# A change to a kernel

A Trainium2 kernel in Tile. Each change is traced through the code before it is run; then its result is given, and at the end why.

## The inputs

From the reference program:

~~~python
D_MODEL = 1024
BATCH = 1
SEQ = 512
DEPTH = 2
CHUNK = 64
Q_BLOCK = 128
EPS = 1e-6
MLA_HEADS = 6
MLA_Q_RANK = 256
MLA_KV_RANK = 128
MLA_NOPE = 64
MLA_ROPE = 32
MLA_V = 64
ROPE_THETA = 10000.0
DIFF_HEADS = 6
DIFF_QK = 32
DIFF_V = 2 * DIFF_QK
CH_HEADS = 4
CH_HD = 64
CH_LEFT = 8
CH_BAND = (CH_LEFT + 1) * CHUNK
REL_MAX = 256
N_REL = REL_MAX + CHUNK
MLA_WIDTH = MLA_HEADS * MLA_V
DIFF_WIDTH = DIFF_HEADS * DIFF_V
CH_WIDTH = CH_HEADS * CH_HD
MIX_WIDTH = MLA_WIDTH + DIFF_WIDTH + CH_WIDTH
IN_MLA = MLA_Q_RANK + MLA_KV_RANK + MLA_ROPE
IN_DIFF = 2 * DIFF_HEADS * 2 * DIFF_QK + DIFF_HEADS * DIFF_V
IN_CH = 3 * CH_WIDTH
IN_WIDTH = IN_MLA + IN_DIFF + IN_CH
D_FF = 2816
CONV_W = 3
DEPTH_2 = 1
N_HEADS_ATTN = 8
HEAD_DIM = 64
D_ATTN = N_HEADS_ATTN * HEAD_DIM
D_SSM = D_MODEL // 2
SSM_GROUP = 16
N_SSM_GROUPS = D_SSM // SSM_GROUP
SSM_STATE = 64
DT_MIN = 1e-3
DT_MAX = 1e-1
N_EXPERT_GROUPS = 4
EXPERTS_PER_GROUP = 8
TOP_K = 2
D_EXPERT = D_MODEL // 4
def setup_inputs(seed=0):
    out = dict(first_inputs(seed))
    for name, value in second_inputs(seed + 1).items():
        if name != "x":
            out[name + "_2"] = value
    return out
def setup_inputs(seed=0):
    import zlib
    import numpy as np
    out = dict(_drawn_inputs(seed))
    spreads = {}
    factors = {'mla_q_norm': 3.001,
     'mla_kv_norm': 2.957,
     'diff_norm': 3.172,
     'mla_out_norm': 2.887,
     'chunk_out_norm': 4.49,
     'norm_mix_g_2': 2.827,
     'q_norm_g_2': 7.855,
     'k_norm_g_2': 5.667,
     'ssm_A_re_2': 64.0,
     'ssm_B_im_2': 2.765,
     'ssm_C_re_2': 2.673,
     'b_router_group_2': 29.057,
     'b_router_expert_2': 8.0,
     'ssm_C_im_2': 2.835,
     'norm_ffn_g_2': 3.905}
    for name, (base, spread) in spreads.items():
        noise = np.random.default_rng([zlib.crc32(name.encode()), seed]).standard_normal(out[name].shape)
        drawn = base * np.exp(spread * noise) if base else spread * noise
        out[name] = __import__('jax').numpy.asarray(drawn.astype(out[name].dtype))
    for name, factor in factors.items():
        out[name] = (out[name] * factor).astype(out[name].dtype)
    return out
~~~

## The kernel

This version passes the check below. Parts that the changes do not touch are left out, as marked.

~~~python
import math
from contextlib import ExitStack
import numpy as np
import concourse.bass as bass
import concourse.tile as tile
from concourse import mybir
F32 = mybir.dt.float32
F32R = mybir.dt.float32r
BF16 = mybir.dt.bfloat16
I32 = mybir.dt.int32
AF = mybir.ActivationFunctionType
OP = mybir.AluOpType
AX = mybir.AxisListType
PSUM = bass.MemoryType.PSUM
DRAM = bass.MemoryType.DRAM
S = 512
D = 1024
KD = 8
EPS = 1e-6
# ... lines 20 to 23 left out
QOFF = [0, 128, 384, 768]
QW = 1280
# ... lines 26 to 40 left out
    _C[_n] = (_o, _w)
    _o += _w
NALL = _o
CAP = 96
NEX = 4
# ... lines 46 to 52 stand in the diff
    def put(name, a):
        o, w = _C[name]
        c[:, o:o + w] = a
    put("ident", np.eye(128))
    put("ones", 1.0)
    put("mchunk", np.where((i[None, :] // 64) <= (i[:, None] // 64), 0.0, NEG))
# ... lines 59 to 80 left out
def _moe_constants():
    c = np.zeros((128, NMC), np.float32)
    i = np.arange(128)
    def put(name, a):
        o, w = _M[name]
        c[:, o:o + w] = a
# ... lines 87 to 91 left out
    put("te", np.tile(np.arange(32), NEX))
# ... lines 93 to 101 left out
def _mtiles(w, cols):
    k = w.shape[0] // 128
    n = len(cols) // 128
    a = w[:, np.asarray(cols)]
    return np.ascontiguousarray(a.reshape(k, 128, n, 128).transpose(2, 1, 0, 3)).reshape(n, 128, k * 128)
# ... lines 107 to 112 left out
def _host(inp):
# ... lines 114 to 118 left out
    wp, wu, wo1, wo2, wfi, wfo, sp, tb = [], [], [], [], [], [], [], []
    jj = np.clip(r(128)[:, None] - r(512)[None, :] + 384, -63, 256) + 63
    swap = np.concatenate([r(16, 32), r(16)])
    for l in range(LAYERS):
# ... lines 123 to 134 left out
        for p in range(3):
            part = []
            for h in (2 * p, 2 * p + 1):
                part.append(_mtiles(uq, np.concatenate([96 * h + r(96), 96 * h + 64 + swap]))[0])
            for h in (2 * p, 2 * p + 1):
                part.append(_mtiles(ukv, 128 * h + r(128))[0])
# ... lines 141 to 148 stand in the diff
        cw = f["ffn_conv_w"][l][:, ug].reshape(3, 44, 128).transpose(2, 1, 0).reshape(128, 132)
        sp.append(np.concatenate([
            _cols(f["attn_norm"][l]), _cols(f["mla_q_norm"][l]), _cols(f["mla_kv_norm"][l]),
            _cols(f["diff_norm"][l]), _cols(f["mla_out_norm"][l]), _cols(f["chunk_out_norm"][l]),
            _cols(f["ffn_norm"][l]), cw, _cols(f["ffn_conv_b"][l][ug])], 1))
        tb.append(f["chunk_rel_bias"][l][:, jj])
# ... lines 155 to 168 left out
    a["wo"] = _mtiles(f["w_out_2"][0], r(D))
# ... lines 170 to 184 left out
    a["br"] = np.concatenate([f["b_router_group_2"][0], f["b_router_expert_2"][0]]).reshape(1, 36)
    a["gffn"] = f["norm_ffn_g_2"].reshape(1, D)
    gu = np.concatenate([f["w_expert_gate_2"][0], f["w_expert_up_2"][0]], 2).reshape(32, 2, 4, 128, 512)
    dn = f["w_expert_down_2"][0].reshape(32, 1, 2, 128, 1024)
    a["we"] = np.concatenate([gu.transpose(0, 1, 3, 2, 4).reshape(32, 2, 128, 2048),
                              dn.transpose(0, 1, 3, 2, 4).reshape(32, 1, 128, 2048)], 1)
# ... lines 191 to 197 stand in the diff
        self.stop, self.dbg = stop, dbg
        self.n = 0
    def T(self, pool, shape, dt, tag):
        self.n += 1
        return pool.tile(shape, dt, tag=tag, name=f"{tag}_{self.n}", bufs=BUFS.get(tag))
    def run(self):
        nc, tc = self.nc, self.tc
        with ExitStack() as c:
            e = c.enter_context
            self.cp = e(tc.tile_pool(name="cp", bufs=1))
            self.dr = e(tc.tile_pool(name="dr", bufs=2, space=DRAM))
            self.pacc = e(tc.tile_pool(name="pacc", bufs=3, space=PSUM))
            self.ps = e(tc.tile_pool(name="ps", bufs=2, space=PSUM))
            self.pt = e(tc.tile_pool(name="pt", bufs=2, space=PSUM))
            self.po = e(tc.tile_pool(name="po", bufs=1, space=PSUM))
            self.smp = e(tc.tile_pool(name="smp", bufs=6))
            self.late = ExitStack()
            with ExitStack() as c2:
                e = c2.enter_context
                self.wfp = e(tc.tile_pool(name="wfp", bufs=3))
                self.wsp = e(tc.tile_pool(name="wsp", bufs=2))
                self.xp = e(tc.tile_pool(name="xp", bufs=2))
# ... lines 220 to 226 stand in the diff
                self.mixer()
            with self.late:
                self.moe()
    def psum(self, pool, tag, shape=(128, 512)):
        return self.T(pool, list(shape), F32, tag)
    def split(self, hi, lo, src, scale=None):
        nc = self.nc
        if scale is None:
            nc.scalar.activation(hi, src, AF.Copy)
            nc.vector.tensor_tensor(lo, src, hi.bitcast(F32), op=OP.subtract)
        else:
            nc.scalar.activation(hi, src, AF.Copy, scale=scale)
            nc.vector.scalar_tensor_tensor(lo, src, scale, hi.bitcast(F32), op0=OP.mult, op1=OP.subtract)
    def mm3(self, out, lh, rh, start, stop):
        mm = self.nc.tensor.matmul
        mm(out, lh[0], rh[0], start=start, stop=False)
        mm(out, lh[0], rh[1], start=False, stop=False)
        self.last_mm = mm(out, lh[1], rh[0], start=False, stop=stop).ins
    def weights(self, src):
        nc = self.nc
        n = src.shape[-1]
        w = self.T(self.wfp, [128, 1024], F32, "w")[:, :n]
        nc.sync.dma_start(w, src)
        hi = self.T(self.wsp, [128, 1024], F32R, "wh")[:, :n]
        lo = self.T(self.wsp, [128, 1024], F32R, "wl")[:, :n]
        self.split(hi, lo, w)
        return hi, lo
    def proj(self, w, o, h, acc, first=True, last=True):
        n = len(h)
        for k in range(n):
            c = slice(o + 128 * k, o + 128 * k + 128)
            self.mm3(acc, (w[0][:, c], w[1][:, c]), h[k], first and k == 0, last and k == n - 1)
    def newton(self, v, n):
        nc = self.nc
        yi = self.T(self.smp, [128, 8], I32, "nyi")[:, :n]
        nc.vector.tensor_scalar(yi, v.bitcast(I32), -0.5, 1597463007.0, op0=OP.mult, op1=OP.add)
        y = yi.bitcast(F32)
        for _ in range(3):
            a = self.T(self.smp, [128, 8], F32, "na")[:, :n]
            nc.vector.tensor_tensor(a, y, y, op=OP.mult)
            nc.vector.scalar_tensor_tensor(a, a, -0.5, v, op0=OP.mult, op1=OP.mult)
            y2 = self.T(self.smp, [128, 8], F32, "ny")[:, :n]
            nc.vector.scalar_tensor_tensor(y2, a, 1.5, y, op0=OP.add, op1=OP.mult)
            y = y2
        return y
    def tok_sums(self, sqs, rhs, n):
        pt = self.psum(self.pt, "t")
        for t in range(4):
            for i, sq in enumerate(sqs):
                self.nc.tensor.matmul(pt[:, n * t:n * t + n], sq[:, 128 * t:128 * t + 128], rhs,
                                      start=i == 0, stop=i == len(sqs) - 1)
        return pt[:, :4 * n]
    def rstd(self, sqs, width, scale=None):
        nc = self.nc
        pt = self.tok_sums(sqs, self.c("ones")[:, 0:1], 1)
        v = self.T(self.smp, [128, 8], F32, "nv")[:, :4]
        nc.vector.tensor_scalar(v, pt, 1.0 / width, EPS, op0=OP.mult, op1=OP.add)
        y = self.newton(v, 4)
        if scale is not None:
            y2 = self.T(self.smp, [128, 8], F32, "ny")[:, :4]
            nc.vector.tensor_scalar(y2, y, scale, None, op0=OP.mult)
            y = y2
        return y
    def bcast(self, y):
        pt = self.psum(self.pt, "t")
# ... lines 292 to 295 left out
    def bcast_sb(self, y, tag="R"):
        pt = self.bcast(y)
        r = self.T(self.rp, [128, 512], F32, tag)
        self.nc.scalar.copy(r, pt)
        return r
    def c(self, name):
        o, w = _C[name]
        if o >= NCST:
            return self.cst2[:, o - NCST:o - NCST + w]
        return self.cst[:, o:o + w]
    def setup(self):
        nc, A, cp = self.nc, self.A, self.cp
# ... lines 308 to 313 left out
        nc.vector.tensor_copy(self.identb, self.c("ident"))
        self.mchunk = self.T(cp, [128, 128], BF16, "mchunk")
        nc.vector.tensor_copy(self.mchunk, self.c("mchunk"))
        self.mcausal = self.T(cp, [128, 128], BF16, "mcausal")
        nc.vector.tensor_copy(self.mcausal, self.c("mcausal"))
        self.CS = self.T(cp, [128, 512], F32, "CS")
        self.Bd = self.T(self.dr, [6, 128, QW], F32, "Bd")
    def tables(self):
        nc, A, cp = self.nc, self.A, self.cp
        with self.tc.tile_pool(name="st", bufs=1) as st:
# ... lines 324 to 332 left out
            R = slice(64, 128)
# ... lines 334 to 343 left out
            nc.scalar.activation(self.CS[R], ang[R], AF.Sin, scale=self.c("sgn")[R])
            dist = self.T(st, [128, QW], F32, "dist")
            for t in range(4):
                n = 128 * (t + 1)
                nc.scalar.activation(dist[:, QOFF[t]:QOFF[t] + n], pf[:, :n], AF.Abs, bias=posq[:, t:t + 1])
            for h in range(6):
# ... lines 350 to 366 stand in the diff
        for bits in (2, 9, 17, None):
            if bits is None:
                p = float(np.float32(rest))
            else:
                p = math.floor(rest * 2.0 ** bits) / 2.0 ** bits
# ... lines 372 to 374 left out
        nc, A = self.nc, self.A
        self.xd = [A["xT"][m] for m in range(KD)]
        self.hn = []
# ... lines 378 to 381 left out
    def h_tile(self, x, m, gain):
# ... lines 383 to 386 left out
        else:
            sq = self.T(self.xp, [128, 512], F32, "sq")
            nc.scalar.activation(sq, x, AF.Square)
            nc.vector.tensor_tensor(self.sqacc, self.sqacc, sq, op=OP.add)
        hi = self.T(self.hb, [128, 512], F32R, "hb")
        lo = self.T(self.hb, [128, 512], F32R, "hb")
        self.split(hi, lo, x, scale=gain)
        self.hn.append((hi, lo))
    def x_new(self, x, m, gain, xd):
        self.nc.sync.dma_start(xd, x)
        self.h_tile(x, m, gain)
# ... lines 398 to 405 stand in the diff
            bank = self.psum(self.pt, "t")
            w = 0
            for kt, off in g:
                for qt in range(kt, 4):
                    c = off + 128 * (qt - kt)
                    nc.tensor.transpose(bank[:, c:c + 128], E[:, QOFF[qt] + 128 * kt:QOFF[qt] + 128 * kt + 128], self.c("ident"))
                    w = max(w, c + 128)
            hi = self.T(self.ap, [128, 512], F32R, "PT")
            lo = self.T(self.ap, [128, 512], F32R, "PT")
            self.split(hi[:, :w], lo[:, :w], bank[:, :w])
# ... lines 416 to 449 stand in the diff
            score(qt, sp[:, :n])
            nc.tensor.matmul(sp[:, n - 128:n], self.identb, mask, start=False, stop=True)
            e = E[:, QOFF[qt]:QOFF[qt] + n]
            mx = self.T(self.smp, [128, 1], F32, "mx")
            if bias is None:
                nc.vector.reduce_max(mx, sp[:, :n], axis=AX.X, negate=True)
                nc.scalar.activation(e, sp[:, :n], AF.Exp, bias=mx, accum_out=sm[:, qt:qt + 1])
            else:
# ... lines 458 to 486 stand in the diff
            self.tables()
# ... lines 488 to 495 stand in the diff
            e = c.enter_context
            self.hp = e(tc.tile_pool(name=f"hid{l}", bufs=40))
            self.fp = e(tc.tile_pool(name=f"ffn{l}", bufs=3))
            self.ffn(l)
    def attention(self, l):
        nc, tc, A, sp = self.nc, self.tc, self.A, self.sp
        h = self.hn
# ... lines 503 to 510 stand in the diff
        nc.gpsimd.dma_start(lamt, A["lam"][l].to_broadcast([128, 128]))
        lv = lamt.rearrange("p (a b c) -> p a b c", a=2, b=2)
        lp = self.T(self.smp, [128, 2, 32], F32, "lp")
        nc.vector.tensor_tensor(lp, lv[:, :, 0, :], lv[:, :, 1, :], op=OP.mult)
        ls = self.T(self.smp, [128, 2], F32, "ls")
        nc.vector.reduce_sum(ls, lp, axis=AX.X)
        le = self.T(self.smp, [128, 2], F32, "le")
        nc.scalar.activation(le, ls, AF.Exp)
        lam = self.T(self.smp, [128, 1], F32, "lam")
        lam_init = 0.8 - 0.6 * math.exp(-0.3 * l)
        nc.vector.tensor_tensor(lam, le[:, 0:1], le[:, 1:2], op=OP.subtract)
        nc.vector.tensor_scalar(lam, lam, lam_init, None, op0=OP.add)
        def gain(name, i):
            return sp[:, SP1[name] + i:SP1[name] + i + 1]
        def mtile(i):
            w = self.weights(wsrc[i])
            acc = self.psum(self.pacc, "acc")
            self.proj(w, 0, h, acc)
            return acc
        def latent(ids, name, width, scale=None):
            hl, sqs = [], []
            for j, i in enumerate(ids):
                acc = mtile(i)
                raw = TF()
                nc.vector.tensor_tensor(raw, acc, R, op=OP.mult)
                sq = self.T(self.xp, [128, 512], F32, "sq")
                nc.scalar.activation(sq, raw, AF.Square)
                sqs.append(sq)
                a, b = QK(), QK()
# ... lines 540 to 545 stand in the diff
        RQ = self.T(self.rp, [128, 512], F32, "RQ")
        nc.scalar.copy(RQ[0:64], pt[0:64])
        nc.vector.tensor_tensor(RQ[64:128], pt[64:128], self.CS[64:128], op=OP.mult)
        Rkv = self.bcast_sb(rkv, "Rkv")
        acc = mtile(3)
        kt = TF()
        U = slice(64, 128)
        nc.vector.tensor_tensor(kt[U], acc[U], R[U], op=OP.mult)
        nc.vector.tensor_tensor(kt[U], kt[U], self.CS[U], op=OP.mult)
        kr = TF()
        nc.vector.tensor_tensor(kr[64:96], kt[64:96], kt[96:128], op=OP.add)
# ... lines 557 to 577 stand in the diff
                acc = self.psum(self.pacc, "acc")
                self.proj(w, 256 * hd, cq, acc)
                t = TF()
                nc.vector.tensor_tensor(t, acc, RQ, op=OP.mult)
                q = (QK(), QK())
                self.split(q[0], q[1], t)
                qs.append(q)
                acc = self.psum(self.pacc, "acc")
                self.proj(w, 512 + 128 * hd, ckv, acc)
                t = TF()
                nc.vector.tensor_tensor(t, acc, Rkv, op=OP.mult)
                k = (QK(), QK())
                self.split(k[0][0:64], k[1][0:64], t[0:64])
                for i, s in enumerate((krh, krl)):
                    nc.sync.dma_start(k[i][U].bitcast(F32), s[U].bitcast(F32))
# ... lines 593 to 599 stand in the diff
                    n = 128 * (qt + 1)
# ... lines 601 to 641 stand in the diff
                    nc.sync.dma_start(k0[gr].bitcast(F32), dk[0, rows, :])
                    nc.sync.dma_start(k1[gr].bitcast(F32), dk[1, rows, :])
                TB = self.T(self.ap, [128, QW], F32, "B")[:, :512]
                nc.sync.dma_start(TB, A["tb"][l, 2 * p + hd])
                nc.scalar.activation(TB, TB, AF.Copy, scale=8.0)
                def score(qt, out, q=q, k0=k0, k1=k1):
                    c = slice(128 * qt, 128 * qt + 128)
# ... lines 649 to 732 stand in the diff
        R = self.bcast_sb(self.rstd([self.sqacc], D))
        hid = []
        def branch(i):
            w = self.weights(A["wfi"][l, i])
            acc = self.psum(self.pacc, "acc")
# ... lines 738 to 748 left out
        for i in range(KF):
# ... lines 750 to 754 left out
            hi = self.T(pool, [128, 512], F32R, tag)
            lo = self.T(pool, [128, 512], F32R, tag)
# ... lines 757 to 766 left out
        self.hn = []
        xold = self.xd
        self.xd = self.xdram()
        for m in range(KD):
# ... lines 771 to 774 left out
            xo = self.T(self.xp, [128, 512], F32, "xs")
# ... lines 776 to 778 left out
            if not last:
                self.x_new(xn, m, self.sp[:, SP1["attn"] + m:SP1["attn"] + m + 1], self.xd[m])
            else:
                self.last_x(xn, m)
    def last_x(self, xn, m):
        nc = self.nc
# ... lines 785 to 791 stand in the diff
            nc.scalar.activation(sq, xn, AF.Square, scale=gf)
            nc.vector.tensor_tensor(self.sqacc2, self.sqacc2, sq, op=OP.add)
        self.x_new(xn, m, sp[:, NSP2 + m:NSP2 + m + 1], self.xd[m])
    def mixer(self):
        nc, tc, A = self.nc, self.tc, self.A
        sp = self.sp
        y1 = self.rstd([self.sqacc], D)
        pt = self.tok_sums([self.sqacc2], self.c("ones")[:, 0:1], 1)
        yy = self.T(self.smp, [128, 8], F32, "na")[:, :4]
        nc.vector.tensor_tensor(yy, y1, y1, op=OP.mult)
        v = self.T(self.smp, [128, 8], F32, "nv")[:, :4]
        nc.vector.scalar_tensor_tensor(v, pt, 1.0 / D, yy, op0=OP.mult, op1=OP.mult)
        nc.vector.tensor_scalar(v, v, EPS, None, op0=OP.add)
# ... lines 805 to 808 left out
        R = self.bcast_sb(y12)
        h = self.hn
        def mtile(i):
            w = self.weights(A["wz"][i])
            acc = self.psum(self.pacc, "acc")
            self.proj(w, 0, h, acc)
            return acc
# ... lines 816 to 822 left out
        with ExitStack() as c:
            e = c.enter_context
            self.sq_ = e(tc.tile_pool(name="ssm", bufs=1))
# ... lines 826 to 834 left out
            for m in range(4):
# ... lines 836 to 840 left out
                hl = self.T(self.sq_, [128, 2, 512], F32R, ("ET", "big", "G1", "G2")[m])
# ... lines 842 to 886 left out
                self.h_tile(xn, m, sp[:, SP2["ffn"] + m:SP2["ffn"] + m + 1])
                bank = self.psum(self.pt, "t")
                for t in range(4):
                    nc.tensor.transpose(bank[:, 128 * t:128 * t + 128], xn[:, 128 * t:128 * t + 128], self.c("ident"))
# ... lines 891 to 905 left out
        nc.vector.tensor_tensor(ang, ang, lo, op=OP.add)
# ... lines 907 to 910 left out
        nc.scalar.activation(ang, ang, AF.Sin, scale=sin_scale)
        return k, ang
    def ssm(self, mtile, R):
        nc, A, P = self.nc, self.A, self.sq_
        TT = nc.vector.tensor_tensor
        Q = lambda tag, shape=(128, 512): self.T(P, list(shape), F32, tag)
        ident = self.c("ident")
# ... lines 918 to 977 left out
        us = []
# ... lines 979 to 988 left out
        for i in range(4):
# ... lines 990 to 1065 left out
            for b in range(2):
                bank = self.psum(self.ps, "s")
# ... lines 1068 to 1075 left out
            bank = self.psum(self.pt, "t")
# ... lines 1077 to 1088 left out
        nc.vector.tensor_tensor(f, acc[r], R[r], op=OP.mult)
        nc.vector.tensor_scalar(f, f, self.sp[r, SP2["bf"]:SP2["bf"] + 1], None, op0=OP.add)
        nc.scalar.activation(g, f, AF.Abs)
        nc.scalar.activation(g, g, AF.Exp, scale=-1.0)
        nc.scalar.activation(g, g, AF.Ln, bias=1.0)
# ... lines 1094 to 1098 left out
        self.fd = self.T(self.dr, [8, 512], F32, "fd")
        nc.sync.dma_start(self.fd, F)
    def forget(self, mtile, R):
        nc, sp = self.nc, self.sp
        TF = lambda: self.T(self.tfp, [128, 512], F32, "tf")
        QK = lambda: self.T(self.qkp, [128, 512], F32R, "qk")
        res = []
        for p in range(4):
            ds = []
            for s, gn in ((0, "qg"), (1, "kg")):
                acc = mtile(13 + 3 * p + s)
                t = TF()
                nc.vector.tensor_tensor(t, acc, R, op=OP.mult)
                sq = self.T(self.xp, [128, 512], F32, "sq")
                nc.scalar.activation(sq, t, AF.Square)
# ... lines 1114 to 1126 stand in the diff
                d = self.T(self.dr, [2, 128, 512], F32, "hld")
                for j in range(2):
                    nc.sync.dma_start(d[j], hl[j].bitcast(F32))
                ds.append(d)
# ... lines 1131 to 1138 stand in the diff
                for g in range(2):
                    gr = slice(64 * g, 64 * g + 64)
                    nc.sync.dma_start(q[gr].bitcast(F32), ds[0][g, rows, :])
                    nc.sync.dma_start(k0[gr].bitcast(F32), ds[1][0, rows, :])
                    nc.sync.dma_start(k1[gr].bitcast(F32), ds[1][1, rows, :])
                B = TF()
                nc.sync.dma_start(B, self.fd[2 * p + hd:2 * p + hd + 1, :].to_broadcast([128, 512]))
                def score(qt, out, q=q, k0=k0, k1=k1):
                    c = slice(128 * qt, 128 * qt + 128)
# ... lines 1148 to 1158 stand in the diff
        return res
    def mc(self, name):
        o, w = _M[name]
        return self.mcst[:, o:o + w]
    def moe(self):
        nc, tc, A = self.nc, self.tc, self.A
        with ExitStack() as c:
            e = c.enter_context
            P = e(tc.tile_pool(name="moe", bufs=1))
            self.mw = e(tc.tile_pool(name="mw", bufs=4))
# ... lines 1169 to 1177 left out
            with tc.tile_pool(name="rt", bufs=1) as self.rt:
                self.route(P)
            self.mx = e(tc.tile_pool(name="mx", bufs=2))
# ... lines 1181 to 1201 left out
    def dynamic(self, ev, jv):
# ... lines 1203 to 1205 left out
        src = self.tab[CAP:].rearrange("(j r) e w -> j r e w", r=128)[bass.ds(jv, 1), :, bass.ds(ev, 1), :]
# ... lines 1207 to 1213 left out
        nc.vector.tensor_tensor(eq, x, mx.to_broadcast([128, 4, n]), op=OP.is_equal)
# ... lines 1215 to 1219 left out
        nc.vector.tensor_tensor(oh, eq, mn.to_broadcast([128, 4, n]), op=OP.is_equal)
        return oh, mx
    def route(self, M):
        nc, tc, A, P = self.nc, self.tc, self.A, self.rt
        TT = nc.vector.tensor_tensor
        ident = self.c("ident")
# ... lines 1226 to 1237 left out
        bank = self.psum(self.pt, "t")
# ... lines 1239 to 1284 left out
        bank = self.psum(self.pt, "t")
# ... lines 1286 to 1303 left out
        tab = self.tab.rearrange("r e w -> (r e) w")
# ... lines 1305 to 1311 left out
        cs = self.T(P, [128, 32 * NEX], F32, "cs")
# ... lines 1313 to 1315 left out
        on = self.T(P, [128, 32 * NEX], F32, "on")
        nc.vector.memset(on, 1.0)
        inc = self.T(P, [128, 32 * NEX], F32, "inc")
        nc.vector.tensor_tensor_scan(inc, on, fl, 0.0, op0=OP.mult, op1=OP.add)
        TT(cs, inc, fl, op=OP.mult)
# ... lines 1321 to 1331 left out
        ld = self.T(self.dr, [2, NLIST], I32, "ld")
# ... lines 1333 to 1336 left out
        self.tc.declare_no_dep(i.ins, group=key, reason="rows of different slots")
# ... lines 1338 to 1348 left out
        ident = self.c("ident")
# ... lines 1350 to 1369 left out
        acc = self.psum(self.pacc, "acc")[:n]
# ... lines 1371 to 1377 left out
        bank = self.psum(self.pt, "t")
# ... lines 1379 to 1408 left out
~~~

## The check

Each version is built for the chip and then run in the instruction-level simulator with its race detector on. The run must end, and the outputs must be finite and agree with the reference within bounds. A version can fail by a data race, a semaphore race, a deadlock, NaN or inf, wrong values, a read of memory that it has not written, or a refusal by the build. The simulator fills memory that was never written with NaN and refuses most reads of bytes that still belong to an earlier tile. Tile gives a tile its slot at its first write; tiles of one tag take their slots in the order in which the code first writes them, while other ready work may be reordered; a deadlock over slots is found when the kernel is built. The race detector takes semaphore waits and drains, with what follows from them, as order. Queue order serves between TensorE's matmuls and transposes, except in the row-tile case below; on another engine it does not order a compute instruction's write after an earlier compute instruction's read, whatever the distance. It also counts as data races, when nothing orders them, two engines on one PSUM bank and 32-partition quadrant, reads included; two matmuls from different row tiles of one tiling mode into one bank and quadrant; and two Pool instructions in which different Q7 cores both read or both write the same 16 partitions, the cores being counted from each operand's start partition. A wait on an engine's compute instruction covers its earlier compute instructions. Most reads of SBUF or PSUM bytes last written under another tensor's name are refused, padding included.

## Change 1, to the kernel above

~~~diff
--- before.py
+++ after.py
@@ -46,7 +46,7 @@
 NLIST = 16
 NPRE = 2
 NSLOT = CAP + 128 * NEX
-NHB = 20
+NHB = 22
 def _constants():
     c = np.zeros((128, NALL), np.float32)
     i = np.arange(128)
@@ -141,8 +141,8 @@
             ups.append(np.concatenate(part, 1))
         wu.append(np.stack(ups))
         wo = f["w_out"][l]
-        wo1.append(_mtiles(np.concatenate([wo[:384], wo[768:], wo[384:640]], 0), r(D)))
-        wo2.append(np.ascontiguousarray(wo[640:768]))
+        wo1.append(_mtiles(np.concatenate([wo[:384], wo[768:]], 0), r(D)))
+        wo2.append(np.ascontiguousarray(_mtiles(wo[384:768], r(D)).reshape(4, 2, 128, 384).transpose(0, 2, 1, 3)).reshape(4, 128, 768))
         ug = np.concatenate([np.concatenate([128 * i + r(128), DFF + 128 * i + r(128)]) for i in range(KF)])
         wfi.append(_mtiles(f["w_ffn_in"][l], ug))
         wfo.append(_mtiles(f["w_ffn_out"][l], r(D)))
@@ -191,7 +191,7 @@
     a["ssdt"] = f["ssm_log_dt_2"].reshape(1, 32)
     a["ssd"] = f["ssm_D_2"].reshape(1, 512)
     return a
-BUFS = {"xs": 2, "sqa": 1, "sqo": 1, "PT": 6, "E": 4, "B": 2, "vf": 1, "od": 1, "ofd": 2, "xh": 4, "xl": 4, "mw": 8, "mh": 4, "ml": 4, "ud": 4, "fd": 1, "xrd": 1, "tab": 1, "yb": 1, "ld": 1, "Bd": 1, "hld": 10, "vd": 5}
+BUFS = {"xs": 2, "sqa": 1, "PT": 6, "E": 4, "B": 2, "V": 2, "u": 3, "lp": 1, "sm": 8, "rs": 8, "ss": 8, "vf": 1, "od": 1, "ofd": 2, "xh": 4, "xl": 4, "mw": 8, "mh": 4, "ml": 4, "ud": 4, "fd": 1, "xrd": 1, "tab": 1, "yb": 1, "ld": 1, "Bd": 1, "hld": 10, "vd": 5}
 class K:
     def __init__(self, tc, A, out, stop=None, dbg=None):
         self.tc, self.nc, self.A, self.out = tc, tc.nc, A, out
@@ -220,7 +220,6 @@
                 self.rp = e(tc.tile_pool(name="rp", bufs=1))
                 self.hb = e(tc.tile_pool(name="hb", bufs=NHB))
                 self.spp = e(tc.tile_pool(name="spp", bufs=2))
-                self.vp = e(tc.tile_pool(name="vp", bufs=1))
                 self.setup()
                 for l in range(LAYERS):
                     self.layer(l)
@@ -350,17 +349,6 @@
                 B = self.T(st, [128, QW], F32, f"B{h % 2}")
                 nc.vector.tensor_scalar(B, dist, -(2.0 ** (-8.0 * (h + 1) / 6)) * 32.0 ** 0.5, None, op0=OP.mult)
                 nc.gpsimd.dma_start(self.Bd[h], B)
-            z = self.T(st, [128, 256], F32, "z")
-            nc.gpsimd.memset(z, 0.0)
-            self.vt = []
-            self.vi = 0
-            for i in range(2):
-                t = []
-                for a in "hl":
-                    v = self.T(self.vp, [128, 4, 192], F32R, f"v{a}{i}")
-                    nc.vector.tensor_copy(v[:, :, 64:128], z.rearrange("p (a b) -> p a b", a=4))
-                    t.append(v)
-                self.vt.append(t)
     def reduce_2pi(self, x, k):
         nc = self.nc
         rest = 2 * math.pi
@@ -398,8 +386,9 @@
     def xdram(self):
         d = self.T(self.dr, [KD, 128, 512], F32, "xd")
         return [d[m] for m in range(KD)]
-    def pv(self, E, vt, hd, o):
-        nc = self.nc
+    def pv(self, E, vt, hd, u):
+        nc = self.nc
+        o = self.psum(self.po, "o")
         groups = [[(0, 0)], [(1, 0), (3, 384)], [(2, 0)]]
         PT = {}
         for g in groups:
@@ -416,34 +405,30 @@
             for kt, off in g:
                 n = 512 - 128 * kt
                 PT[kt] = (hi[:, off:off + n], lo[:, off:off + n])
-        vh, vl = vt
-        s = slice(64 * hd, 64 * hd + 128)
         for i, kt in enumerate((0, 1, 3, 2)):
-            self.mm3(o[:, 128 * kt:512], (vh[:, kt, s], vl[:, kt, s]), PT[kt],
-                     hd == 0 and i == 0, hd == 1 and i == 3)
+            c = slice(128 * kt, 512)
+            v = vt[:, hd, kt].rearrange("p a c -> p (a c)")
+            if i < 3:
+                nc.tensor.matmul(o[:, c], v, PT[kt][0], start=i == 0, stop=False)
+            nc.tensor.matmul(o[0:64, c], v[:, 0:64], PT[kt][1], start=False, stop=False)
+        self.last_mm = nc.tensor.matmul(o[:, c], v, PT[kt][0], start=False, stop=True).ins
+        r = slice(64 * hd, 64 * hd + 64)
+        nc.vector.tensor_copy(u[r], o[64:128])
+        nc.vector.tensor_tensor(u[r], u[r], o[0:64], op=OP.add)
     def vtile(self, src, parts):
         nc = self.nc
-        i = self.vi
-        self.vi = (i + 1) % len(self.vt)
-        hi, lo = self.vt[i]
+        vt = self.T(self.ap, [128, 2, 4, 2, 64], F32R, "V")
         bank = self.psum(self.pt, "t")
-        bv = bank.rearrange("p (k b c) -> p k b c", k=4, b=2)
+        bv = bank.rearrange("p (b k c) -> p b k c", k=4, b=2)
         ident = self.c("ident")
         for b, (a, p) in enumerate(zip(src, parts)):
             for k in range(4):
-                n = p.stop - p.start
-                if n == 128:
-                    nc.tensor.transpose(bank[:, 128 * k:128 * k + 128], a[:, 128 * k:128 * k + 128], ident)
-                else:
-                    nc.tensor.transpose(bv[:, k, b, :], a[p, 128 * k:128 * k + 128], ident[p, p])
-        dh = hi.rearrange("p k (b c) -> p k b c", b=3)[:, :, 0:3:2, :]
-        dl = lo.rearrange("p k (b c) -> p k b c", b=3)[:, :, 0:3:2, :]
-        self.split(dh, dl, bv)
-        return hi, lo
-    def softmax(self, score, bias=None, scale=1.0, mask=None):
+                nc.tensor.transpose(bv[:, b, k, :], a[p, 128 * k:128 * k + 128], ident[p, p])
+        self.split(vt[:, :, :, 0, :], vt[:, :, :, 1, :], bv)
+        return vt
+    def softmax(self, score, sm, bias=None, scale=1.0, mask=None):
         nc = self.nc
         E = self.T(self.ap, [128, QW], F32, "E")
-        sm = self.T(self.smp, [128, 4], F32, "sm")
         for qt in range(4):
             n = 128 * (qt + 1)
             sp = self.psum(self.ps, "s")
@@ -458,29 +443,31 @@
                 nc.vector.tensor_tensor_reduce(out=e, in0=sp[:, :n], in1=bias(qt, n), scale=-scale, scalar=3.0e38,
                                                op0=OP.add, op1=OP.min, accum_out=mx)
                 nc.scalar.activation(e, e, AF.Exp, bias=mx, scale=-1.0, accum_out=sm[:, qt:qt + 1])
-        r = self.T(self.smp, [128, 4], F32, "rs")
-        nc.vector.reciprocal(r, sm)
-        return E, r
-    def normalise(self, E, r, eng):
-        nc = self.nc
-        for qt in range(4):
-            e = E[:, QOFF[qt]:QOFF[qt] + 128 * (qt + 1)]
-            if eng == "v":
-                nc.vector.tensor_scalar(e, e, r[:, qt:qt + 1], None, op0=OP.mult)
-            else:
-                nc.scalar.activation(e, e, AF.Copy, scale=r[:, qt:qt + 1])
-    def o_raw(self, o, i, ofd):
-        nc = self.nc
-        t = self.T(self.tfp, [128, 512], F32, "tf")
-        nc.vector.tensor_copy(t, o)
-        nc.sync.dma_start(ofd[i], t)
-        if i == 0:
-            self.sqo = self.T(self.xp, [128, 512], F32, "sqo")
-            nc.scalar.activation(self.sqo, t, AF.Square)
-        else:
-            sq = self.T(self.xp, [128, 512], F32, "sq")
-            nc.scalar.activation(sq, t, AF.Square)
-            nc.vector.tensor_tensor(self.sqo, self.sqo, sq, op=OP.add)
+        return E
+    def sums(self):
+        return self.T(self.smp, [128, 4, 2], F32, "sm")
+    def recip(self, sm):
+        r = self.T(self.smp, [128, 4, 2], F32, "rs")
+        self.nc.vector.reciprocal(r, sm)
+        return r
+    def bcast2(self, f):
+        pt = self.psum(self.pt, "t")
+        for t in range(4):
+            for h in range(2):
+                self.nc.tensor.matmul(pt[64 * h:64 * h + 64, 128 * t:128 * t + 128], f[:, t, h:h + 1].to_broadcast([128, 64]),
+                                      self.c("ident"), start=True, stop=True)
+        return pt
+    def square_sums(self, u, r=None):
+        nc = self.nc
+        sq = self.T(self.xp, [128, 512], F32, "sq")
+        nc.scalar.activation(sq, u, AF.Square)
+        pt = self.tok_sums([sq], self.c("half"), 2).rearrange("p (t h) -> p t h", h=2)
+        if r is None:
+            return pt
+        v = self.T(self.smp, [128, 4, 2], F32, "ss")
+        nc.vector.tensor_tensor(v, pt, r, op=OP.mult)
+        nc.vector.tensor_tensor(v, v, r, op=OP.mult)
+        return v
     def layer(self, l):
         tc = self.tc
         if l == 0:
@@ -488,8 +475,7 @@
         with ExitStack() as c:
             e = c.enter_context
             self.ap = e(tc.tile_pool(name=f"ap{l}", bufs=4))
-            self.qkp = e(tc.tile_pool(name=f"qk{l}", bufs=14))
-            self.stp = e(tc.tile_pool(name=f"st{l}", bufs=8))
+            self.qkp = e(tc.tile_pool(name=f"qk{l}", bufs=20))
             self.tfp = e(tc.tile_pool(name=f"tf{l}", bufs=5))
             self.attention(l)
         with ExitStack() as c:
@@ -503,8 +489,8 @@
         wsrc = A["wp"][l]
         HB = lambda dt=F32R: self.T(self.hb, [128, 512], dt, "hb")
         TF = lambda dt=F32: self.T(self.tfp, [128, 512], dt, "tf")
+        UT = lambda: self.T(self.tfp, [128, 512], F32, "u")
         QK = lambda: self.T(self.qkp, [128, 512], F32R, "qk")
-        ST = lambda: self.T(self.stp, [128, 512], F32R, "st")
         y = self.rstd([self.sqacc], D)
         R = self.bcast_sb(y)
         lamt = TF()[:, :128]
@@ -540,6 +526,45 @@
                 self.split(a, b, raw, scale=gain(name, j))
                 hl.append((a, b))
             return hl, self.rstd(sqs, width, scale)
+        def spill(i):
+            acc = mtile(i)
+            t = TF()
+            nc.vector.tensor_tensor(t, acc, R, op=OP.mult)
+            hl = TF(F32R), TF(F32R)
+            self.split(hl[0], hl[1], t)
+            d = self.T(self.dr, [2, 128, 512], F32, "hld")
+            for j in range(2):
+                nc.sync.dma_start(d[j], hl[j].bitcast(F32))
+            return d
+        def spill_v(i):
+            acc = mtile(i)
+            t = TF()
+            nc.vector.tensor_tensor(t, acc, R, op=OP.mult)
+            d = self.T(self.dr, [128, 512], F32, "vd")
+            nc.sync.dma_start(d, t)
+            return d
+        def spill3(i):
+            return spill(i), spill(i + 1), spill_v(i + 2)
+        def values(d):
+            vf = self.T(self.tfp, [128, 512], F32, "vf")
+            nc.sync.dma_start(vf, d)
+            return self.vtile([vf, vf], (slice(0, 64), slice(64, 128)))
+        def norm_out(us, rs, sq, name):
+            v = sq[0]
+            for x in sq[1:]:
+                nc.vector.tensor_tensor(v, v, x, op=OP.add)
+            v4 = self.T(self.smp, [128, 8], F32, "nv")[:, :4]
+            nc.vector.tensor_tensor(v4, v[:, :, 0], v[:, :, 1], op=OP.add)
+            nc.vector.tensor_scalar(v4, v4, 1.0 / (128 * len(us)), EPS, op0=OP.mult, op1=OP.add)
+            y = self.newton(v4, 4).unsqueeze(2).to_broadcast([128, 4, 2])
+            res = []
+            for i, (u, r) in enumerate(zip(us, rs)):
+                nc.vector.tensor_tensor(r, r, y, op=OP.mult)
+                nc.vector.scalar_tensor_tensor(u, u, gain(name, i), self.bcast2(r), op0=OP.mult, op1=OP.mult)
+                hl = HB(), HB()
+                self.split(hl[0], hl[1], u)
+                res.append(hl)
+            return res
         cq, rq = latent((0, 1), "mq", 256, 96.0 ** -0.5)
         ckv, rkv = latent((2,), "mkv", 128)
         pt = self.bcast(rq)
@@ -557,21 +582,7 @@
         nc.vector.tensor_copy(kr[96:128], kr[64:96])
         krh, krl = QK(), QK()
         self.split(krh[U], krl[U], kr[U])
-        od = self.T(self.dr, [KD, 2, 128, 512], F32, "od")
-        def put(j, t):
-            a, b = TF(F32R), TF(F32R)
-            self.split(a, b, t)
-            for i, v in enumerate((a, b)):
-                nc.sync.dma_start(od[j, i], v.bitcast(F32))
-        def norm_out(ofd, n, name, j):
-            rr = self.bcast_sb(self.rstd([self.sqo], 128 * n), "Ro")
-            for i in range(n):
-                t = TF()
-                nc.sync.dma_start(t, ofd[i])
-                nc.vector.scalar_tensor_tensor(t, t, gain(name, i), rr, op0=OP.mult, op1=OP.mult)
-                put(j + i, t)
-        ofd = self.T(self.dr, [3, 128, 512], F32, "ofd")
-        for p in range(3):
+        def mla(p):
             w = self.weights(A["wu"][l, p])
             qs, ks, vs = [], [], []
             for hd in range(2):
@@ -593,7 +604,7 @@
                 ks.append(k)
                 vs.append(t)
             vt = self.vtile(vs, (U, U))
-            o = self.psum(self.po, "o")
+            u, sm = UT(), self.sums()
             for hd in range(2):
                 def score(qt, out, q=qs[hd], k=ks[hd]):
                     c = slice(128 * qt, 128 * qt + 128)
@@ -601,41 +612,17 @@
                     nc.tensor.matmul(out, q[0][:, c], k[0][:, :n], start=True, stop=False)
                     nc.tensor.matmul(out, q[0][:, c], k[1][:, :n], start=False, stop=False)
                     nc.tensor.matmul(out, q[1][:, c], k[0][:, :n], start=False, stop=False)
-                E, r = self.softmax(score, mask=self.mchunk)
-                self.normalise(E, r, "s")
-                self.pv(E, vt, hd, o)
-            self.o_raw(o, p, ofd)
-        norm_out(ofd, 3, "mout", 0)
-        def spill(i):
-            acc = mtile(i)
-            t = TF()
-            nc.vector.tensor_tensor(t, acc, R, op=OP.mult)
-            hl = TF(F32R), TF(F32R)
-            self.split(hl[0], hl[1], t)
-            d = self.T(self.dr, [2, 128, 512], F32, "hld")
-            for j in range(2):
-                nc.sync.dma_start(d[j], hl[j].bitcast(F32))
-            return d
-        def spill_v(i):
-            acc = mtile(i)
-            t = TF()
-            nc.vector.tensor_tensor(t, acc, R, op=OP.mult)
-            d = self.T(self.dr, [128, 512], F32, "vd")
-            nc.sync.dma_start(d, t)
-            return d
-        def values(d):
-            vf = self.T(self.tfp, [128, 512], F32, "vf")
-            nc.sync.dma_start(vf, d)
-            return self.vtile([vf], [slice(0, 128)])
-        chunk = [(spill(13 + 3 * p), spill(14 + 3 * p), spill_v(15 + 3 * p)) for p in range(2)]
-        ofd = self.T(self.dr, [3, 128, 512], F32, "ofd")
-        for p in range(2):
-            dq, dk, dv = chunk[p]
+                E = self.softmax(score, sm[:, :, hd], mask=self.mchunk)
+                self.pv(E, vt, hd, u)
+            r = self.recip(sm)
+            return u, r, self.square_sums(u, r)
+        def chunk(p, src):
+            dq, dk, dv = src
             vt = values(dv)
-            o = self.psum(self.po, "o")
+            u, sm = UT(), self.sums()
             for hd in range(2):
                 rows = slice(64 * hd, 64 * hd + 64)
-                q, k0, k1 = ST(), ST(), ST()
+                q, k0, k1 = QK(), QK(), QK()
                 for g in range(2):
                     gr = slice(64 * g, 64 * g + 64)
                     nc.sync.dma_start(q[gr].bitcast(F32), dq[g, rows, :])
@@ -649,84 +636,89 @@
                     n = 128 * (qt + 1)
                     nc.tensor.matmul(out, q[:, c], k0[:, :n], start=True, stop=False)
                     nc.tensor.matmul(out, q[:, c], k1[:, :n], start=False, stop=False)
-                E, r = self.softmax(score, bias=lambda qt, n: TB[:, 384 - 128 * qt:512], scale=0.125, mask=self.mchunk)
-                self.normalise(E, r, "v")
-                self.pv(E, vt, hd, o)
-            self.o_raw(o, p, ofd)
-        norm_out(ofd, 2, "cout", 3)
+                E = self.softmax(score, sm[:, :, hd], bias=lambda qt, n: TB[:, 384 - 128 * qt:512], scale=0.125, mask=self.mchunk)
+                self.pv(E, vt, hd, u)
+            r = self.recip(sm)
+            return u, r, self.square_sums(u, r)
         scale_d = 32.0 ** -0.5
-        for p in range(3):
-            diff = (spill(4 + 3 * p), spill(5 + 3 * p), spill_v(6 + 3 * p))
+        def diff(p, src):
             stacks = []
             for s in range(2):
-                d = diff[s]
                 tiles = []
                 for i in range(4):
-                    t = ST()
+                    t = QK()
                     for g in range(4):
                         part = g // 2 if s == 0 else g % 2
-                        nc.sync.dma_start(t[32 * g:32 * g + 32].bitcast(F32), d[part, 32 * i:32 * i + 32, :])
+                        nc.sync.dma_start(t[32 * g:32 * g + 32].bitcast(F32), src[s][part, 32 * i:32 * i + 32, :])
                     tiles.append(t)
                 stacks.append(tiles)
-            vt = values(diff[2])
-            o = self.psum(self.po, "o")
+            vt = values(src[2])
+            u, sm = UT(), self.sums()
             for hd in range(2):
                 B = self.T(self.ap, [128, QW], F32, "B")
                 nc.sync.dma_start(B, self.Bd[2 * p + hd])
+                sm1 = self.T(self.smp, [128, 4], F32, "sm1")
                 es = []
                 for m in range(2):
                     def score(qt, out, q=stacks[0][2 * hd + m], k=stacks[1][2 * hd + m]):
                         nc.tensor.matmul(out, q[:, 128 * qt:128 * qt + 128], k[:, :128 * (qt + 1)], start=True, stop=False)
-                    es.append(self.softmax(score, bias=lambda qt, n: B[:, QOFF[qt]:QOFF[qt] + n], scale=scale_d, mask=self.mchunk))
-                (E0, r0), (E1, r1) = es
-                rl = self.T(self.smp, [128, 4], F32, "rs")
-                nc.vector.tensor_scalar(rl, r1, lam, None, op0=OP.mult)
-                self.normalise(E1, rl, "s")
+                    es.append(self.softmax(score, sm[:, :, hd] if m == 0 else sm1, bias=lambda qt, n: B[:, QOFF[qt]:QOFF[qt] + n],
+                                           scale=scale_d, mask=self.mchunk))
+                f = self.T(self.smp, [128, 4], F32, "lf")
+                nc.vector.reciprocal(f, sm1)
+                nc.vector.scalar_tensor_tensor(f, sm[:, :, hd], lam, f, op0=OP.mult, op1=OP.mult)
                 for qt in range(4):
                     c = slice(QOFF[qt], QOFF[qt] + 128 * (qt + 1))
-                    nc.vector.scalar_tensor_tensor(E0[:, c], E0[:, c], r0[:, qt:qt + 1], E1[:, c], op0=OP.mult, op1=OP.subtract)
-                self.pv(E0, vt, hd, o)
-            ot = TF()
-            nc.vector.tensor_copy(ot, o)
-            sq = self.T(self.xp, [128, 512], F32, "sq")
-            nc.scalar.activation(sq, ot, AF.Square)
-            pt = self.tok_sums([sq], self.c("half"), 2)
+                    nc.vector.scalar_tensor_tensor(es[0][:, c], es[1][:, c], f[:, qt:qt + 1], es[0][:, c], op0=OP.mult, op1=OP.subtract)
+                self.pv(es[0], vt, hd, u)
+            r = self.recip(sm)
+            ss = self.square_sums(u, r)
             v = self.T(self.smp, [128, 8], F32, "nv")
-            nc.vector.tensor_scalar(v, pt, 1.0 / 64, EPS, op0=OP.mult, op1=OP.add)
-            yy = self.newton(v, 8)
-            rep = self.T(self.tfp, [128, 8, 64], F32, "tf")
-            nc.scalar.activation(rep, yy.unsqueeze(2).to_broadcast([128, 8, 64]), AF.Copy, scale=1.0 - lam_init)
-            pt = self.psum(self.pt, "t")
-            rf = rep.rearrange("p a b -> p (a b)")
-            for t in range(4):
-                nc.tensor.matmul(pt[:, 128 * t:128 * t + 128], rf[:, 128 * t:128 * t + 128], self.c("ident"), start=True, stop=True)
-            nc.vector.scalar_tensor_tensor(ot, ot, gain("diff", p), pt, op0=OP.mult, op1=OP.mult)
-            put(5 + p, ot)
-        o_all = []
-        for j in range(KD):
-            a, b = HB(), HB()
-            for i, v in enumerate((a, b)):
-                nc.sync.dma_start(v.bitcast(F32), od[j, i])
-            o_all.append((a, b))
+            nc.vector.tensor_scalar(v, ss.rearrange("p t h -> p (t h)"), 1.0 / 64, EPS, op0=OP.mult, op1=OP.add)
+            yy = self.newton(v, 8).rearrange("p (t h) -> p t h", h=2)
+            nc.vector.scalar_tensor_tensor(r, yy, lam_init - 1.0, r, op0=OP.mult, op1=OP.mult)
+            nc.vector.scalar_tensor_tensor(u, u, gain("diff", p), self.bcast2(r), op0=OP.mult, op1=OP.mult)
+            hl = HB(), HB()
+            self.split(hl[0], hl[1], u)
+            return hl
         xold = self.xd
         self.xd = self.xdram()
+        xa = []
+        def first_part(ms):
+            for m in ms:
+                w = self.weights(A["wo1"][l, m])
+                acc = self.psum(self.pacc, "acc")
+                self.proj(w, 0, o1, acc)
+                xo = self.T(self.xp, [128, 512], F32, "xs")
+                nc.sync.dma_start(xo, xold[m])
+                x = HB(F32)
+                nc.vector.tensor_tensor(x, acc, xo, op=OP.add)
+                xa.append(x)
+        cs = [spill3(13)]
+        res = [mla(0)]
+        cs.append(spill3(16))
+        res.append(mla(1))
+        ds = [spill3(4)]
+        res.append(mla(2))
+        ds.append(spill3(7))
+        o1 = norm_out(*zip(*res), "mout")
+        res = [chunk(0, cs[0])]
+        ds.append(spill3(10))
+        res.append(chunk(1, cs[1]))
+        o1 = o1 + norm_out(*zip(*res), "cout")
+        o2 = []
+        for p in range(3):
+            o2.append(diff(p, ds[p]))
+            first_part(((0, 1, 2), (3, 4, 5), (6, 7))[p])
+        self.hn = []
         for m in range(KD):
-            w = self.weights(A["wo1"][l, m])
+            if m % 2 == 0:
+                w = self.weights(A["wo2"][l, m // 2])
             acc = self.psum(self.pacc, "acc")
-            self.proj(w, 0, o_all[:7], acc)
-            xo = self.T(self.xp, [128, 512], F32, "xs")
-            nc.sync.dma_start(xo, xold[m])
-            nc.vector.tensor_tensor(xo, acc, xo, op=OP.add)
-            nc.sync.dma_start(self.xd[m], xo)
-        self.hn = []
-        w = self.weights(A["wo2"][l])
-        for m in range(KD):
-            acc = self.psum(self.pacc, "acc")
-            self.proj(w, 128 * m, o_all[7:], acc)
-            xo = self.T(self.xp, [128, 512], F32, "xs")
-            nc.sync.dma_start(xo, self.xd[m])
-            nc.vector.tensor_tensor(xo, acc, xo, op=OP.add)
-            self.x_new(xo, m, gain("ffn", m), self.xd[m])
+            self.proj(w, 384 * (m % 2), o2, acc)
+            x = xa[m]
+            nc.vector.tensor_tensor(x, acc, x, op=OP.add)
+            self.x_new(x, m, gain("ffn", m), self.xd[m])
     def ffn(self, l):
         nc, A, sp = self.nc, self.A, self.sp
         h = self.hn
@@ -785,7 +777,7 @@
         sp = self.sp
         gf = sp[:, SP2["fin"] + m:SP2["fin"] + m + 1]
         if m == 0:
-            self.sqacc2 = self.T(self.rp, [128, 512], F32, "Ro")
+            self.sqacc2 = self.T(self.rp, [128, 512], F32, "Rkv")
             nc.scalar.activation(self.sqacc2, xn, AF.Square, scale=gf)
         else:
             sq = self.T(self.xp, [128, 512], F32, "sq")
@@ -1114,13 +1106,7 @@
                 pt = self.tok_sums([sq], self.c("half"), 2)
                 v = self.T(self.smp, [128, 8], F32, "nv")
                 nc.vector.tensor_scalar(v, pt, 1.0 / 64, EPS, op0=OP.mult, op1=OP.add)
-                yy = self.newton(v, 8)
-                rep = self.T(self.tfp, [128, 8, 64], F32, "tf")
-                nc.scalar.activation(rep, yy.unsqueeze(2).to_broadcast([128, 8, 64]), AF.Copy)
-                rf = rep.rearrange("p a b -> p (a b)")
-                pt = self.psum(self.pt, "t")
-                for i in range(4):
-                    nc.tensor.matmul(pt[:, 128 * i:128 * i + 128], rf[:, 128 * i:128 * i + 128], self.c("ident"), start=True, stop=True)
+                pt = self.bcast2(self.newton(v, 8).rearrange("p (t h) -> p t h", h=2))
                 nc.vector.scalar_tensor_tensor(t, t, sp[:, SP2[gn]:SP2[gn] + 1], pt, op0=OP.mult, op1=OP.mult)
                 hl = QK(), QK()
                 self.split(hl[0], hl[1], t)
@@ -1131,8 +1117,8 @@
             acc = mtile(13 + 3 * p + 2)
             vf = TF()
             nc.vector.tensor_tensor(vf, acc, R, op=OP.mult)
-            vt = self.vtile([vf], [slice(0, 128)])
-            o = self.psum(self.po, "o")
+            vt = self.vtile([vf, vf], (slice(0, 64), slice(64, 128)))
+            u, sm = TF(), self.sums()
             for hd in range(2):
                 rows = slice(64 * hd, 64 * hd + 64)
                 q, k0, k1 = QK(), QK(), QK()
@@ -1148,11 +1134,10 @@
                     n = 128 * (qt + 1)
                     nc.tensor.matmul(out, q[:, c], k0[:, :n], start=True, stop=False)
                     nc.tensor.matmul(out, q[:, c], k1[:, :n], start=False, stop=False)
-                E, r = self.softmax(score, bias=lambda qt, n, B=B: B[:, :n], scale=0.125, mask=self.mcausal)
-                self.normalise(E, r, "s")
-                self.pv(E, vt, hd, o)
-            t = TF()
-            nc.vector.tensor_copy(t, o)
+                E = self.softmax(score, sm[:, :, hd], bias=lambda qt, n, B=B: B[:, :n], scale=0.125, mask=self.mcausal)
+                self.pv(E, vt, hd, u)
+            t = u
+            nc.vector.tensor_tensor(t, u, self.bcast2(self.recip(sm)), op=OP.mult)
             a, b = (self.T(self.yap, [128, 512], F32R, "ya") for _ in range(2))
             self.split(a, b, t)
             res.append((a, b))
~~~

### Trace

1. Hunks in order.
- `NHB` 20 to 22.
- `wo1` drops the diff rows (5 tiles); `wo2` becomes [4,128,768].
- `BUFS`: adds V 2, u 3, lp 1, sm/rs/ss 8; drops sqo.
- Pool `vp` and the zero-padded `vt` setup in `tables` go.
- `pv`: own `o` tile per head, hi and lo of V stacked in the stationary operand, result folded into SBUF `u`.
- `vtile`: new tile "V" [128,2,4,2,64]; transposes are always of 64 partitions, into one "t" bank.
- `softmax` takes `sm`; `normalise` and `o_raw` go; `sums`, `recip`, `bcast2`, `square_sums` come.
- `qkp` 14 to 20, `stp` goes.
- `attention`: `spill3`, `values`, `norm_out` in SBUF, `mla`/`chunk`/`diff` as functions, reordered; `first_part` keeps `xa` in "hb".
- `sqacc2` takes tag "Rkv".
- `forget`: `bcast2`, `vtile([vf, vf], ...)`, `u = TF()`.

2. `vtile` as called by `values` and `forget`: `self.vtile([vf, vf], (slice(0, 64), slice(64, 128)))`. The line is `nc.tensor.transpose(bv[:, b, k, :], a[p, 128 * k:128 * k + 128], ident[p, p])`.
- b=0, k=0..3: operands on partitions 0:64, output columns 64k of `bank` (0 to 255), partitions 0:128.
- b=1, k=0..3: operands on partitions 64:128, output columns 256 to 511, partitions 0:128.
- `bank` is one [128,512] F32 tile: 2 KiB, one bank.
The Trainium skill (TensorE: Matmul & The Clock Gate) states that the row of the tile position follows the SBUF start partition of the operands. So b=0 runs in the row tile at 0 and b=1 in the row tile at 64, both with 64 rows, the same tiling mode.

3. Is there an order between trip (b=0, k=3) and trip (b=1, k=0)? They are neighbours on TensorE. Both read `vf` and `ident`, which were ready before the first transpose, so the second needs no fresh wait for inputs. The columns are disjoint (192:256 against 256:320), so no data dependency arises, and Tile gives two TensorE instructions queue order only. The Trainium skill (PSUM — Partial Sum Buffer) states that different row tiles may not access one bank at the same time and that software has to synchronise them. The check counts this pair as a data race: one bank, all four quadrants shared, no semaphore or drain between. The old code took the `n == 128` branch here, a single full-array tile; that branch is removed. Finding: a race on every schedule.

4. `mla` calls `self.vtile(vs, (U, U))`: both heads start at partition 64, one row tile, so queue order serves. The first racing call in program order is `values(dv)` in `chunk(0, cs[0])` of layer 0, after three `mla` calls and the first `norm_out`. What comes before it matters next.

5. `pv` accumulation. `v` is [128, 128] with hi in columns 0:64 and lo in 64:128; (a c) is contiguous, stride 64 then 1. i=0, kt=0: `start=True` over `o[:, 0:512]`, all four quadrants, bits cleared then set on all 512 columns. Then `o[0:64, c]` adds hi times PT lo. kt=1, 3 add on columns 128:512 and 384:512. For i=3, kt=2, the lo matmul comes first and the closing matmul uses the leftover `c`, `v`, `kt` = 2: columns 256:512. Every term appears once. All have 128 rows, so no row tiles differ. `o[0:64]` holds hi·hi + hi·lo, `o[64:128]` lo·hi; the sum is the three-term product.

6. The fold: `tensor_copy(u[r], o[64:128])`, then `tensor_tensor(u[r], u[r], o[0:64])`. One PSUM input and one SBUF input each, so the rule about two SBUF inputs in different quadrants is not engaged. Whether the builder accepts the shift of 64 partitions is not shown; starts are 0 and 64. Head 1's `o` waits for the release of head 0's (`po` bufs=1), which needs only these two VectorE reads. hd=0 writes `u[0:64]`, hd=1 `u[64:128]`, before `square_sums` reads all 128.

7. `bcast2`: stationary `f[:, t, h:h + 1].to_broadcast([128, 64])`, 128 rows, output partitions 64h:64h+64: column tiles, not row tiles. Each matmul is `start=True, stop=True`; later starts clear bits but not data, and nothing accumulates. 4×2 matmuls cover all 128×512 elements. Out[64h+j, 128t+q] = f[q, t, h], matching `u`. Acceptance of a zero-step stationary operand is not shown.

8. Values. `sm[:, :, hd][:, qt:qt+1]` is written for 4 qt × 2 hd before `recip`. In `diff`: f = sm0·lam/sm1; es0 becomes f·E1 − E0 = −sm0·(P0 − lam·P1). r = 1/sm0; `ss` squares the sign away; `lam_init - 1.0` restores it, giving (1 − lam_init)·yy·o. `norm_out`: widths 128×3 = 384 and 128×2 = 256, right. `wo1` rows 0:384 then 768:1024 match `o1` = mla + chunk; `wo2[m // 2]` at 384·(m % 2) matches three `o2` tiles.

9. "hb" slots, 22. The 16 `h` tiles live until `spill3(10)`. `norm_out` "mout" takes 6: 22. `spill3(10)` needs w, acc, tf, hld, vd and no "hb", so `h` is freed. Then cout 4 (10 live), diff 0 +2, three `xa` (15), diff 1 +2, +3 (20), diff 2 +2 (22). `xa[6]` waits for a free slot; `o1` is freed only after the projection for m=7. With `pacc` bufs=3, acc for m=6 is held and m=7 takes another, frees 10 `o1` tiles, and both adds proceed. `xs` bufs=2 holds both `xo`. The cycle does not close. Final loop: 6 + 8 live, two added and one `xa` freed per trip; m=0..6 reach 21 live, and m=7's projection frees `o2`.

10. Other tags. "hld" 10: five `spill3` calls make 10 tiles. "vd" 5: five. "u" 3: three `mla` results live until `norm_out`. "qk" 20 in `mla`: cq 4, ckv 2, kr 2, q/k 8 = 16. "tf" 5: `kt`, `kr` end before the spills; `mla` holds two `vs` plus a transient. In `forget`, `u` gets its slot at the first fold, beside one `B` per head. "Rkv" for `sqacc2`: last read in layer 1's `mla(2)`, before `last_x` writes.

11. Space per partition: hb +4 KiB; qk+st 44 to 40 KiB; vp −12 KiB; V +8 KiB; u +6 KiB; sqo, Ro −4 KiB. Attention does not grow. The FFN phase gains 4 and loses 12 and more. The total cannot be formed, and the direction is down. Removed blocks (`normalise`, `od` round trip, `z`) carried only Tile-made waits.

12. Weighing. Slot counts close, values trace right, and two builder acceptances (steps 6, 7) are unseen and carry no verdict. The pair in step 3 is certain on every schedule and is first met in `chunk(0, ...)` of layer 0. Forecast: the build succeeds and the race detector reports two row tiles writing one PSUM bank in `vtile`.

Verdict before the run: it fails with a data race (chance of passing: 7 in 100).

### Result

The version failed with a data race.

~~~text
PsumBankConflict: PSUM bank conflict (core 0): PE WRITE(t_427_1694) and the earlier PE WRITE(t_427_1694) both use PSUM bank 6, partitions 0-31, and nothing orders them: the earlier instruction is PE instruction #767 and engine PE is only synchronized with PE instructions through #746. PSUM collision: two Tensor Engine matmuls from different row tiles (stationary operands at SBUF partitions 0 and 64, tiling mode 64x128) write the same PSUM bank quadrant (partitions 0-127 and 0-127) without ordering. The PE array runs different row tiles of one tiling mode concurrently; on trn2 this is NRT error 1004 (PSUM_COLLISION) at 4 or more fp32 columns per matmul and silently wrong sums at 1-2 columns.
Prior Instruction I-1698 :  PE Matmult out=[dt.float32@t_427_1694_set+192:[[512, 128], [1, 64]]] in=[dt.float32@cst_1_93_set:[[516, 64], [1, 64]], dt.float32@vf_425_1691_set+384:[[512, 64], [1, 128]]] start_tensor_calc=True stop_tensor_calc=True is_transpose=True tile_size=(64, 128) tile_position=(0, 0) 
Current Instruction I-1699 :  PE Matmult out=[dt.float32@t_427_1694_set+256:[[512, 128], [1, 64]]] in=[dt.float32@cst_1_93_set+33088:[[516, 64], [1, 64]], dt.float32@vf_425_1691_set+32768:[[512, 64], [1, 128]]] start_tensor_calc=True stop_tensor_calc=True is_transpose=True tile_size=(64, 128) tile_position=(64, 0) 
~~~

## Trying a fix

Step 3 found it. I-1698 and I-1699 are the transposes b=0, k=3 (offset 192, stationary operand at partition 0) and b=1, k=0 (offset 256, partition 64) into `t_427_1694`, bank 6. Whole `vf` tiles need one full-array row tile, in `values` and `forget` alike.

~~~diff
--- before.py
+++ after.py
@@ -408,5 +408,5 @@
         for i, kt in enumerate((0, 1, 3, 2)):
             c = slice(128 * kt, 512)
-            v = vt[:, hd, kt].rearrange("p a c -> p (a c)")
+            v = vt[:, kt, hd].rearrange("p a c -> p (a c)")
             if i < 3:
                 nc.tensor.matmul(o[:, c], v, PT[kt][0], start=i == 0, stop=False)
@@ -418,11 +418,14 @@
     def vtile(self, src, parts):
         nc = self.nc
-        vt = self.T(self.ap, [128, 2, 4, 2, 64], F32R, "V")
+        vt = self.T(self.ap, [128, 4, 2, 2, 64], F32R, "V")
         bank = self.psum(self.pt, "t")
-        bv = bank.rearrange("p (b k c) -> p b k c", k=4, b=2)
+        bv = bank.rearrange("p (k b c) -> p k b c", k=4, b=2)
         ident = self.c("ident")
         for b, (a, p) in enumerate(zip(src, parts)):
             for k in range(4):
-                nc.tensor.transpose(bv[:, b, k, :], a[p, 128 * k:128 * k + 128], ident[p, p])
+                if p.stop - p.start == 128:
+                    nc.tensor.transpose(bank[:, 128 * k:128 * k + 128], a[:, 128 * k:128 * k + 128], ident)
+                else:
+                    nc.tensor.transpose(bv[:, k, b, :], a[p, 128 * k:128 * k + 128], ident[p, p])
         self.split(vt[:, :, :, 0, :], vt[:, :, :, 1, :], bv)
         return vt
@@ -549,5 +552,5 @@
             vf = self.T(self.tfp, [128, 512], F32, "vf")
             nc.sync.dma_start(vf, d)
-            return self.vtile([vf, vf], (slice(0, 64), slice(64, 128)))
+            return self.vtile([vf], [slice(0, 128)])
         def norm_out(us, rs, sq, name):
             v = sq[0]
@@ -1118,5 +1121,5 @@
             vf = TF()
             nc.vector.tensor_tensor(vf, acc, R, op=OP.mult)
-            vt = self.vtile([vf, vf], (slice(0, 64), slice(64, 128)))
+            vt = self.vtile([vf], [slice(0, 128)])
             u, sm = TF(), self.sums()
             for hd in range(2):
~~~

Four 128-row transposes now fill the bank from one row tile; `mla` keeps both heads at partition 64. Head b, block k stands at columns 128k + 64b, which `bv`, the reordered "V" tile and `vt[:, kt, hd]` all follow. Tile sizes and slot counts stay, and the build that reached the simulator accepted the rest. The remaining risk is a fault after the first `chunk`, such as values in `diff` or `forget`. Chance of passing: 85 in 100.

The patched version passed the check.

The run confirms the repair as a whole in the simulator; the patched version was not run on a chip. It cures the fault: each bank that `vtile` fills now takes a single row tile, with no wait added and the rest of the change kept. No run tested the `forget` hunk alone. The try says that whole `vf` tiles "need one full-array row tile", which is too strict; two PSUM tiles, one per half, would also separate the row tiles.

## Why change 1 failed

The deciding rule is in the Trainium skill (PSUM — Partial Sum Buffer): different row tiles may not access one bank at the same time, and software must order them. In the passing kernel the 64-partition transposes served only `(U, U)`, a single row tile, while the `n == 128` branch took whole tiles. By that page a chip raises error 1004 from 4 fp32 columns per matmul.

The trace in hindsight. The forecast was right, and step 3 decided it. Step 4's placing in `chunk(0, cs[0])` is likely; the message names `vf`, not the call.

Step 6 is wrong in a detail that does not touch its conclusion: the `tensor_copy` has a single input, in PSUM, and only the `tensor_tensor` has one input in each memory.

Steps 6 and 7 left open whether the builder takes the 64-partition shift and the zero-step stationary operand. It took both, and the patched version keeps those lines. Its pass also bears out, in the simulator, the values of steps 5 and 8 and the slot counts of steps 9 and 10.

Step 10 gave no slot count for `forget`, whose pool lines are left out, and step 11 gave only a direction for the space, no total. The trace named no second fault.

To carry over. When a change splits a full 128-partition transpose or matmul into parts that start on different partitions, list each instruction's operand start partition against its output bank. Different row tiles of one tiling mode writing one bank and quadrant need separate PSUM tiles, a wait or an explicit drain, even on disjoint columns.
